# A change to a kernel

A Trainium2 kernel in raw Bass for eight cores. Each change is traced through the code before it is run; then its result is given, and at the end why.

## The inputs

From the reference program:

~~~python
D_MODEL = 1024
BATCH = 8
SEQ = 2048
DEPTH = 1
D_CONV = D_MODEL // 2
CONV_WIDTH = 3
N_HEADS = 8
N_KV_HEADS = 2
HEAD_DIM = 64
D_ATTN = N_HEADS * HEAD_DIM
IDX_HEADS = 8
IDX_DIM = 64
TOPK_MAX = 256
Q_BLOCK = 128
N_BRANCH = 2
D_FF = 4 * D_MODEL
LN_EPS = 1e-5
ALPHA = (2 * DEPTH) ** 0.25
BETA = (8 * DEPTH) ** -0.25
IN_SIZES = (D_CONV, D_CONV, D_CONV,
            N_HEADS * HEAD_DIM, N_KV_HEADS * HEAD_DIM, N_KV_HEADS * HEAD_DIM,
            IDX_HEADS * IDX_DIM, IDX_DIM, IDX_HEADS,
            N_BRANCH * D_MODEL)
D_IN = sum(IN_SIZES)
def setup_inputs(seed: int = 0) -> dict:
    key = jax.random.key(seed)
    ks = jax.random.split(key, 16)
    f32 = jnp.float32
    nrm = lambda k, shape, scale: jax.random.normal(k, shape, f32) * scale
    x = jax.random.normal(ks[0], (BATCH, SEQ, D_MODEL), f32)
    w_in = nrm(ks[1], (DEPTH, D_MODEL, D_IN), D_MODEL ** -0.5)
    conv_w = nrm(ks[2], (DEPTH, CONV_WIDTH, D_CONV), CONV_WIDTH ** -0.5)
    idx_k_norm_g = 1.0 + nrm(ks[3], (DEPTH, IDX_DIM), 0.02)
    idx_k_norm_b = nrm(ks[4], (DEPTH, IDX_DIM), 0.02)
    w_branch = nrm(ks[5], (DEPTH, N_BRANCH, D_CONV, D_MODEL), BETA * D_CONV ** -0.5)
    w_o = nrm(ks[6], (DEPTH, D_MODEL, D_MODEL), BETA * D_MODEL ** -0.5)
    ln1_g = 1.0 + nrm(ks[7], (DEPTH, D_MODEL), 0.02)
    ln1_b = nrm(ks[8], (DEPTH, D_MODEL), 0.02)
    w_up = nrm(ks[9], (DEPTH, D_MODEL, D_FF), BETA * D_MODEL ** -0.5)
    w_down = nrm(ks[10], (DEPTH, D_FF, D_MODEL), BETA * D_FF ** -0.5)
    ln2_g = 1.0 + nrm(ks[11], (DEPTH, D_MODEL), 0.02)
    ln2_b = nrm(ks[12], (DEPTH, D_MODEL), 0.02)
    return {"x": x, "w_in": w_in, "conv_w": conv_w,
            "idx_k_norm_g": idx_k_norm_g, "idx_k_norm_b": idx_k_norm_b,
            "w_branch": w_branch, "w_o": w_o, "ln1_g": ln1_g, "ln1_b": ln1_b,
            "w_up": w_up, "w_down": w_down, "ln2_g": ln2_g, "ln2_b": ln2_b}
~~~

## The kernel

This version passes the check below. Parts that the changes do not touch are left out, as marked.

~~~python
import numpy as np
import ml_dtypes
import concourse.bass as bass
import concourse.mybir as mybir
from concourse.bass_utils import run_bass_kernel_spmd
F32 = mybir.dt.float32
BF16 = mybir.dt.bfloat16
ALU = mybir.AluOpType
AF = mybir.ActivationFunctionType
AX = mybir.AxisListType
S = 2048
D = 1024
NT = S // 128
NCH = D // 128
D_IN = 4936
DFF = 4096
NF = DFF // 128
ALPHA = 2.0 ** 0.25
LN_EPS = 1e-5
TOPK = 256
NIT = 10
NEG = -1.0e30
MASKNEG = -30000.0
PAIRS = 7
RELUS = 8
C_B, C_C, C_U, C_Q, C_K, C_V, C_QI, C_KI, C_WI, C_GA, C_GB = 0, 512, 1024, 1536, 2048, 2176, 2304, 2816, 2880, 2888, 3912
KB = 1024
class Signal:
    def __init__(self, nc, name, counts):
        self.title = name
        self.sem = nc.alloc_semaphore(name)
        self.count = 0
        self.known = name in counts
        self.counts = counts.setdefault(name, {})
    def on(self, event, by=1):
        self.count += by
        self.counts[event] = self.count
        return self.sem, by
    def name(self, event):
        self.counts[event] = self.count
    def at(self, event):
        if self.known and event not in self.counts and min([x for x in event if isinstance(x, int)], default=0) >= 0:
            raise KeyError((self.title, event))
        return self.sem, self.counts.get(event, 0)
    def all(self, events):
        return self.sem, max(self.at(e)[1] for e in events)
    def now(self):
        return self.sem, self.count
class Engine:
    def __init__(self, eng):
        self.eng = eng
        self.passed = {}
    def wait_ge(self, sem, count):
        if count > self.passed.get(sem.num, 0):
            self.passed[sem.num] = count
            self.eng.wait_ge(sem, count)
class Bank:
    def __init__(self, psum, number, before):
        self.f32 = psum[:, number * 512:(number + 1) * 512]
        self.bf16 = self.f32.bitcast(BF16)
        self.number = number
        self.before = before
        self.freed = []
    def free(self, signal, event):
        self.freed.append((signal.title, event))
class Banks:
    def __init__(self, nc, released, planned):
        self.psum = nc.alloc_psum_tensor("psum", [128, 4096], F32)
        self.planned = planned
        self.groups = {}
        self.latest = {}
        self.released = released
    def take(self, group):
        b = self.planned[group]
        before = self.latest.get(b)
        self.latest[b] = group
        self.groups[group] = Bank(self.psum, b, self.released.get(before, ()))
        return self.groups[group]
    def of(self, group):
        return self.groups[group]
def ix_cols(i, kc):
    return min(512, 128 * (i + 1) - kc * 512)
def at_cols(m, j):
    return 512 * (m + 1) - max(512 * m, 128 * j)
def n_kc(i):
    return (128 * (i + 1) + 511) // 512
IX = [(i, kc, h) for i in range(2, NT) for kc in range(n_kc(i)) for h in range(8)]
IX_AT = {x: n for n, x in enumerate(IX)}
AT = [(m, hp, j) for m in range(4) for hp in range(4) for j in range(4 * m + 4)]
AT_AT = {x: n for n, x in enumerate(AT)}
def at_all(kind, ms):
    return [(kind, m, hp, j) for m in ms for hp in range(4) for j in range(4 * m + 4)]
def ixa_all(m):
    return [("ixa",) + x for x in IX if x[0] // 4 == m]
def merge_all(kinds, ms=range(4)):
    return [(kind, dc, m) for kind in kinds for m in ms for dc in range(NCH)]
def ym_all():
    return [("ym", m, hp) for m in range(4) for hp in range(4)]
def proj_all():
    return [(kind, j, 3) for kind in ("qi", "q") for j in range(4)] + [("k", 3), ("v", 3)]
def before(table, n, back):
    return table[n - back] if n >= back else (n - back,)
def proj_units(m):
    tiles = range(4 * m, 4 * m + 4)
    units = [("x", t) for t in tiles]
    if m < 3:
        units += [("xl", t + 4) for t in tiles]
    units += [("ki", m)] + [("qi", j, m) for j in range(4)] + [("kn", m), ("kit", m)]
    return units + [("q", j, m) for j in range(4)] + [("k", m), ("v", m)]
def index_units(p):
    units = []
    for i in (2 * p, 2 * p + 1):
        units.append(("dw", i))
        for kc in range(n_kc(i)):
            units += [("ixa", i, kc, h) for h in range(8)] + [("ixb", i, kc, h) for h in range(8)] + [("ixe", i, kc)]
        units.append(("range", i))
    return units
def bisect_units(p):
    units = []
    for it in range(NIT):
        units += [("bis", 2 * p, it), ("bis", 2 * p + 1, it)]
    for i in (2 * p, 2 * p + 1):
        units += [("mask", i)] + [("mk", i, j0) for j0 in range(0, i + 1, 8)]
    return units
def attention_units(m):
    units = []
    for hp in range(4):
        for j in range(4 * m + 4):
            units += [("sc", m, hp, j), ("pv", m, hp, j)]
        units += [("nrm", m, hp, 0), ("nrm", m, hp, 1), ("rcp", m, hp), ("ym", m, hp)]
    return units
def conv_units():
    units = [("cw", 0), ("cw", 1)]
    for j in range(4):
        for m in range(4):
            units += [("cc", j, m), ("cu", j, m), ("cb", j, m)]
        if j < 2:
            units.append(("cw", j + 2))
    return units
def merge_units(m):
    units = [("ya", m)]
    for dc in range(NCH):
        units += [("ga", dc, m), ("gb", dc, m), ("pp", dc, m)]
    return units
def norm_units(tiles):
    units = []
    for t in tiles:
        units += [("wo", t), ("ln", t), ("lh", t), ("nb", t), ("hT", t)]
        if t + 3 < NT:
            units.append(("xr", t + 3))
    return units
# ... lines 152 to 174 left out
    def __init__(self, engine, unit, us, after, take, frees, lag):
        self.engine, self.unit, self.us, self.after = engine, unit, us, after
        self.take, self.frees, self.lag = take, frees, lag
def mm(n):
    return n / 2400 + 0.004
def act_us(n):
    return 0.17 + n / 1200
def dve_us(n):
    return 0.16 + n / 960
def evict_us(n, packed=1):
    return act_us(n), 0.16 + n / (960 * packed)
def parts_of(u):
    kind = u[0]
    out = []
    def all_on(engine, units):
        return [(engine, x) for x in units]
    def part(engine, us, after=(), take=(), frees=(), lag=0.0):
        out.append(Part(engine, u, us, [a for a in after if min([x for x in a[1] if isinstance(x, int)], default=0) >= 0], take, frees, lag))
    if kind == "const":
# ... lines 194 to 211 left out
    elif kind in ("qi", "q", "k", "v"):
        m = u[-1]
        part("pe", 8 * mm(512), [("any", ("x", 4 * m + t)) for t in range(4)] + [("pool", ("xl", 3)) if kind == "qi" else ("pool", ("load", "w_q"))], take=[u])
        after = [("pe", u)]
# ... lines 216 to 221 left out
        part("any", (0.8, 1.0) if kind == "v" else evict_us(512), after, frees=[u])
    elif u == ("load", "w_q"):
        part("pool", 10.0, lag=6.0)
    elif kind == "dw":
        i = u[1]
        part("pool", 1.92, [("dve", ("ki", i // 4)), ("pe", ("ixb", i - 2, n_kc(i - 2) - 1, 7) if i >= 4 else ("ixb", -1))])
    elif kind == "ixa":
        _, i, kc, h = u
        n, m = ix_cols(i, kc), i // 4
        part("pe", mm(n), [("any", ("kit", kc)), ("any", ("qi", h // 2, m))], take=[u])
        part("any", evict_us(n), [("pe", u), ("pe", ("ixb",) + before(IX, IX_AT[i, kc, h], RELUS))], frees=[u])
    elif kind == "ixb":
        _, i, kc, h = u
        after = [("any", ("ixa", i, kc, h)), ("pool", ("dw", i))]
        if h > 0:
            after.append(("pe", ("ixb", i, kc, h - 1)))
        part("pe", mm(ix_cols(i, kc)), after, take=[("sacc", i, kc)] if h == 0 else [])
    elif kind == "ixe":
        _, i, kc = u
        after = [("pe", ("ixb", i, kc, 7))]
# ... lines 242 to 250 left out
        _, i, it = u
        n = 128 * (i + 1)
        after = [("pool", ("bis", i, it - 1)), ("dve", ("range", i))]
# ... lines 254 to 258 left out
        part("dve", 0.3 + 0.6 * 0.128 * (u[1] + 1), [("pool", ("bis", u[1], NIT - 1))])
    elif kind == "mk":
        _, i, j0 = u
        m, nb = i // 4, min(8, i + 1 - j0)
        part("pe", nb * 0.06, [("dve", ("mask", i))], take=[u])
        part("any", evict_us(128 * nb, 2), [("pe", u)] + (all_on("pe", at_all("sc", [m - 2])) if m > 1 else []), frees=[u])
    elif kind == "sc":
        _, m, hp, j = u
        n = at_cols(m, j)
        after = [("any", ("q", hp, m)), ("any", ("k", j // 4)), ("dve", ("const",))]
        for i in range(max(2, 4 * m), 4 * m + 4):
            after += [("any", ("mk", i, j0)) for j0 in range(0, i + 1, 8)]
        part("pe", 4 * mm(n), after, take=[u + (0,), u + (1,)])
        part("act", 2 * act_us(n), [("pe", u), ("pe", ("pv",) + before(AT, AT_AT[m, hp, j], 4))], frees=[u + (0,), u + (1,)])
    elif kind == "pv":
        _, m, hp, j = u
        after = [("act", ("sc", m, hp, j)), ("any", ("v", j // 4))]
        if j > 0:
            after.append(("pe", ("pv", m, hp, j - 1)))
        part("pe", 2 * mm(at_cols(m, j)), after, take=[("acc", m, hp, 0), ("acc", m, hp, 1)] if j == 0 else [])
    elif kind == "nrm":
        _, m, hp, g = u
        n = 4 * m + hp
        after = [("pe", ("pv", m, hp, 4 * m + 3)), ("sp", ("nrm", (n - 2) // 4, (n - 2) % 4, g)), ("dve", ("ym", (n - 2) // 4, (n - 2) % 4))]
        part("any", evict_us(512), after, frees=[("acc", m, hp, g)])
        part("sp", 0.1, [("any", u), ("dve", ("rcp", (n - 2) // 4, (n - 2) % 4))], lag=2.2)
# ... lines 285 to 292 left out
    elif kind in ("cc", "cu", "cb"):
# ... lines 294 to 301 left out
            part("act", 0.72, [("dve", u), ("dve", ("cb",) + last)])
        else:
            part("dve", 2.2, [("pe", u), ("act", ("cu", j, m)), ("sp", ("cb", (n - 2) // 4, (n - 2) % 4))], frees=[u])
            part("sp", 0.1, [("dve", u)], lag=2.5)
    elif u == ("load", "w_g"):
        part("pool", 3.6, all_on("dve", [("mask", i) for i in range(2, NT)]), lag=22.0)
    elif u == ("load", "w_p"):
        part("pool", 2.7, [("pool", ("load", "w_g"))] + [("pe", ("mk", i, j0)) for i in (14, 15) for j0 in (0, 8)] + [("pe", ("ixb", 15, 3, 7))], lag=14.0)
    elif u == ("load", "w_o"):
        part("pool", 2.0, all_on("pe", at_all("sc", [3])), lag=14.0)
        part("sp", 0.2, all_on("pe", at_all("pv", [3])), lag=5.0)
    elif kind == "ya":
        m = u[1]
        part("sp", 0.1, [("sp", ("cb", j, x)) for j in range(4) for x in range(m + 1)] + all_on("pe", merge_all(["pp"], [m - 2]) if m > 1 else ixa_all(2) + ixa_all(3)), lag=3.5)
    elif kind in ("ga", "gb"):
        dc, m = u[1:]
        n = 8 * m + dc
        part("pe", 8 * mm(512), [("pool", ("load", "w_g"))], take=[u])
        part("act", act_us(512), [("pe", u), ("dve", ("pp", (n - 2) % 8, (n - 2) // 8) if n > 1 else ("pp", -1)), ("pe", ("ixb", 15, 3, 7))], frees=[u])
# ... lines 321 to 324 left out
        after = [("pe", u), ("act", ("ga", dc, m)), ("act", ("gb", dc, m)), ("pool", ("pp", (n - 2) % 8, (n - 2) // 8) if n > 1 else ("pp", -1))]
# ... lines 326 to 358 left out
        _, g, f = u
# ... lines 360 to 367 left out
        _, g, t = u
# ... lines 369 to 381 left out
URGENT = ("bis", "mask", "mk", "range", "ixe", "nrm", "rcp", "ym", "dw")
EARLY = ("const", "xl", "x", "ki", "kn", "kit", "qi", "q", "k", "v", "ixa", "ixb", "sc", "pv", "cc", "cu", "cb", "mk")
def banks_for(group):
    kind = group[0]
    if kind == "acc":
        return (6, 7)
    if kind == "sacc":
        return (5,)
    if kind in ("wo", "hT", "up", "down") or (kind in ("ga", "gb", "pp") and group[2] > 0):
        return tuple(range(8))
    return tuple(range(5))
# ... lines 393 to 472 left out
    def choose(groups, bank_free, now):
        taken = []
        for g in groups:
            usable = [b for b in banks_for(g) if bank_free[b] <= now and b not in taken]
            if not usable:
                return None
            taken.append(min(usable, key=lambda b: bank_free[b]))
        return taken
class Ctx:
    pass
def declare(nc, counts, released, plan):
# ... lines 484 to 486 left out
    def din(name, shape, dt=F32):
        return nc.dram_tensor(name, list(shape), dt, kind="ExternalInput").ap()
# ... lines 489 to 505 left out
    k.out_d = nc.dram_tensor("out", [S, D], F32, kind="ExternalOutput").ap()
    k.h_scr = nc.dram_tensor("h_scr", [S, D], F32, kind="Internal").ap()
    k.y_scr = nc.dram_tensor("y_scr", [128, 4, S], BF16, kind="Internal").ap()
    k.r_scr = nc.dram_tensor("r_scr", [2, 2, 512], F32, kind="Internal").ap()
# ... lines 510 to 514 left out
    nc.alloc_sbuf_tensor("slab", [128, int(nc.sbuf_usable_end) - base - 64], mybir.dt.uint8)
    def at(offset, name, shape, dt):
        t = nc.alloc_sbuf_tensor_at(name, [128] + list(shape), dt, offset=base + int(offset))
        return t[tuple(slice(None) for _ in range(len(shape) + 1))]
    k.ident = at(0, "ident", [128], BF16)
# ... lines 520 to 527 left out
    k.sm = [[at(2304 + 256 * (2 * i + e), "tk%d%d" % (i, e), [64], F32) for e in range(2)] for i in range(2)]
# ... lines 529 to 538 left out
    k.kT = at(58 * KB, "kT", [S], BF16)
    k.V = [at((62 + 4 * g) * KB, "V%d" % g, [NT, 128], BF16) for g in range(2)]
    k.y_bT = [at((70 + 4 * m) * KB, "y_bT%d" % m, [4, 512], BF16) for m in range(4)]
    k.maskT = [at((86 + 12 * i) * KB, "maskT%d" % i, [12 + 4 * i, 512], BF16) for i in range(2)]
    k.score = [at((114 + 8 * i) * KB, "score%d" % i, [S], F32) for i in range(4)]
    k.xb = [at((114 + 8 * i + 6) * KB, "xb%d" % i, [D], BF16) for i in range(4)]
    k.junk = [at((146 + 4 * e) * KB, "junk%d" % e, [S], BF16) for e in range(2)]
    k.rtmp = [at((154 + i) * KB, "rtmp%d" % i, [512], BF16) for i in range(8)]
    k.dw = [at((162 + 2 * i) * KB, "dw%d" % i, [8, 128], BF16) for i in range(2)]
    k.ptile = [at((166 + i) * KB, "pt%d" % i, [512], BF16) for i in range(8)]
    k.yt = [[at((174 + 4 * i + 2 * g) * KB, "yt%d%d" % (i, g), [512], F32) for g in range(2)] for i in range(2)]
    k.rcb = [at((182 + 2 * i) * KB, "rcb%d" % i, [512], F32) for i in range(2)]
    k.w_qi = at(186 * KB, "w_qi", [NCH, 512], BF16)
    k.w_q = at(194 * KB, "w_q", [NCH, 512], BF16)
    k.w_k = at(202 * KB, "w_k", [NCH, 128], BF16)
    k.w_v = at(204 * KB, "w_v", [NCH, 128], BF16)
    k.w_kw = at(206 * KB, "w_kw", [NCH, 72], BF16)
    k.w_cv = [[at((186 + 6 * i + 2 * s) * KB, "w_cv%d%d" % (i, s), [NCH, 128], BF16) for s in range(3)] for i in range(2)]
    k.c_sb = at(198 * KB, "c_sb", [512], F32)
# ... lines 558 to 577 left out
    k.ps = Banks(nc, released, plan.bank)
    k.signals = {}
    def signal(name):
        k.signals[name] = Signal(nc, name, counts)
        return k.signals[name]
# ... lines 583 to 601 left out
    def by(unit):
        return k.dve_done if plan.who.get(unit) == "dve" else k.act_done
    k.by = by
    return k
def pe_program(k, units):
    nc, ps, by = k.nc, k.ps, k.by
    pe = Engine(nc.tensor)
    done, act, dve, pool = k.pe_done, k.act_done, k.dve_done, k.pool_done
    def bank(group):
        b = ps.take(group)
        for signal, event in b.before:
            pe.wait_ge(*k.signals[signal].at(event))
        return b
    def project(group, p, w, x, rows, n=NCH):
        for c in range(n):
            i = nc.tensor.matmul(p, w(c), x[:, c, rows], start=(c == 0), stop=(c == n - 1))
        i.then_inc(*done.on(group))
    for u in units:
        kind = u[0]
# ... lines 621 to 646 left out
        elif kind in ("qi", "q", "k"):
# ... lines 648 to 650 left out
            for t in range(4 * m, 4 * m + 4):
                pe.wait_ge(*by(("x", t)).at(("x", t)))
            if kind == "k":
                project(u, b.f32, lambda c: k.w_k[:, c, :], k.xT, slice(m * 512, (m + 1) * 512))
# ... lines 655 to 657 left out
        elif kind == "v":
# ... lines 659 to 661 left out
            for t in range(4 * m, 4 * m + 4):
                pe.wait_ge(*by(("x", t)).at(("x", t)))
                for c in range(NCH):
                    i = nc.tensor.matmul(b.f32[:, (t % 4) * 128:(t % 4 + 1) * 128], k.xT[:, c, t * 128:(t + 1) * 128], k.w_v[:, c, :],
                                         start=(c == 0), stop=(c == NCH - 1))
            i.then_inc(*done.on(u))
        elif kind == "ixa":
            _, i_, kc, h = u
            n, m, e2 = ix_cols(i_, kc), i_ // 4, h % 2
            b = bank(u)
            pe.wait_ge(*by(("kit", kc)).at(("kit", kc)))
            pe.wait_ge(*by(("qi", h // 2, m)).at(("qi", h // 2, m)))
            nc.tensor.matmul(b.f32[:, 0:n], k.qiT[m % 2][64 * e2:64 * e2 + 64, h // 2, (i_ % 4) * 128:(i_ % 4 + 1) * 128],
                             k.kiT2[64 * e2:64 * e2 + 64, kc * 512:kc * 512 + n], start=True, stop=True).then_inc(*done.on(u))
        elif kind == "ixb":
            _, i_, kc, h = u
# ... lines 678 to 681 left out
            pe.wait_ge(*pool.at(("dw", i_)))
            pe.wait_ge(*by(a).at(a))
            nc.tensor.matmul(ps.of(("sacc", i_, kc)).f32[:, 0:n], k.dw[i_ % 2][:, h, :], k.rtmp[IX_AT[i_, kc, h] % RELUS][:, 0:n],
                             start=(h == 0), stop=(h == 7)).then_inc(*done.on(u))
# ... lines 686 to 693 left out
        elif kind == "sc":
            _, m, hp, j = u
            n = at_cols(m, j)
            c0 = 512 - n
            banks = [bank(u + (g,)) for g in range(2)]
            pe.wait_ge(*by(("q", hp, m)).at(("q", hp, m)))
            pe.wait_ge(*by(("k", j // 4)).at(("k", j // 4)))
            for g in range(2):
                nc.tensor.matmul(banks[g].f32[:, 0:n], k.kT[64 * g:64 * g + 64, j * 128:(j + 1) * 128], k.qT[m][64 * g:64 * g + 64, hp, c0:512],
                                 start=True, stop=False)
            for i_ in range(max(2, 4 * m), 4 * m + 4):
                for j0 in range(0, i_ + 1, 8):
                    pe.wait_ge(*by(("mk", i_, j0)).at(("mk", i_, j0)))
            if m == 0:
                pe.wait_ge(*dve.at(("mask0",)))
            for g in range(2):
                nc.tensor.matmul(banks[g].f32[:, 0:n], k.ident, k.maskT[m % 2][:, j, c0:512], start=False, stop=True).then_inc(*done.on(u + (g,)))
            done.name(u)
        elif kind == "pv":
            _, m, hp, j = u
            n = at_cols(m, j)
            if j == 0:
                for g in range(2):
                    bank(("acc", m, hp, g))
            pe.wait_ge(*by(("v", j // 4)).at(("v", j // 4)))
            for g in range(2):
                pe.wait_ge(*act.at(("exp", m, hp, j, g)))
                nc.tensor.matmul(ps.of(("acc", m, hp, g)).f32[:, 512 - n:512], k.V[g][:, j, :], k.ptile[2 * (AT_AT[m, hp, j] % 4) + g][:, 0:n],
                                 start=(j == 0), stop=(j == 4 * m + 3)).then_inc(*done.on(u + (g,)))
            done.name(u)
        elif kind in ("cc", "cu", "cb"):
            j, m = u[1:]
            b = bank(u)
            w = k.w_cv[j % 2][("cc", "cu", "cb").index(kind)]
            pe.wait_ge(*k.cv_in[j % 2].at(("in", j)))
            project(u, b.f32, lambda c: w[:, c, :], k.xT, slice(m * 512, (m + 1) * 512))
        elif kind in ("ga", "gb"):
# ... lines 731 to 765 left out
        elif kind == "up":
# ... lines 767 to 770 left out
            for t in range(4 * g, 4 * g + 4):
                pe.wait_ge(*by(("hT", t)).at(("hT", t)))
            project(u, b.f32, lambda c: k.wup[n % 4][:, c, (f % 4) * 128:(f % 4 + 1) * 128], k.hT[g], slice(0, 512))
        elif kind == "down":
# ... lines 775 to 784 left out
def act_program(k, units):
    nc, ps, by = k.nc, k.ps, k.by
    act = Engine(nc.scalar)
    done, pe, dve, pool = k.act_done, k.pe_done, k.dve_done, k.pool_done
    for u in units:
        kind = u[0]
# ... lines 791 to 800 left out
        elif kind in ("qi", "q"):
# ... lines 802 to 805 left out
            elif kind == "q" and m == 3:
                act.wait_ge(*pe.all(at_all("sc", [0])))
            nc.scalar.copy(out=(k.qiT[m % 2] if kind == "qi" else k.qT[m])[:, j, :], in_=ps.of(u).f32).then_inc(*done.on(u))
            ps.of(u).free(done, u)
        elif kind == "k":
# ... lines 811 to 822 left out
        elif kind == "ixa":
            _, i_, kc, h = u
            n, r = ix_cols(i_, kc), IX_AT[i_, kc, h]
            act.wait_ge(*pe.at(u))
            act.wait_ge(*pe.at(("ixb",) + before(IX, r, RELUS)))
            nc.scalar.activation(out=k.rtmp[r % RELUS][:, 0:n], in_=ps.of(u).f32[:, 0:n], func=AF.Relu).then_inc(*done.on(u))
            ps.of(u).free(done, u)
        elif kind == "bis":
# ... lines 831 to 834 left out
            if it == 0:
                act.wait_ge(*dve.at(("tab", i_)))
                if i_ > 3:
                    act.wait_ge(*pe.all([("mk", i_ - 2, j0) for j0 in range(0, i_ - 1, 8)]))
            else:
                act.wait_ge(*pool.at(("mid", i_, it - 1)))
            act.wait_ge(*done.now())
            nc.scalar.activation(out=k.junk[0][:, 0:n], in_=k.score[2 * (p % 2)][:, 0:n], func=AF.Sign, bias=sm[:, 8:9], scale=1.0,
                                 accum_out=sm[:, 36 + it:37 + it]).then_inc(*done.on(("cnt", i_, it)))
        elif kind == "mk":
            _, i_, j0 = u
            m, off, nb = i_ // 4, i_ % 4 * 128, min(8, i_ + 1 - j0)
            act.wait_ge(*pe.at(u))
            if m > 1:
                act.wait_ge(*pe.all(at_all("sc", [m - 2])))
            nc.scalar.copy(out=k.maskT[m % 2][:, j0:j0 + nb, off:off + 128],
                           in_=ps.of(u).bf16[:, 0:nb * 128].rearrange("p (j t) -> p j t", j=nb)).then_inc(*done.on(u))
            ps.of(u).free(done, u)
        elif kind == "sc":
            _, m, hp, j = u
            n, a = at_cols(m, j), AT_AT[m, hp, j]
            for g in range(2):
                act.wait_ge(*pe.at(u + (g,)))
                act.wait_ge(*pe.at(("pv",) + before(AT, a, 4) + (g,)))
                nc.scalar.activation(out=k.ptile[2 * (a % 4) + g][:, 0:n], in_=ps.of(u + (g,)).f32[:, 0:n], func=AF.Exp, scale=0.125).then_inc(*done.on(("exp", m, hp, j, g)))
                ps.of(u + (g,)).free(done, ("exp", m, hp, j, g))
        elif kind == "nrm":
            _, m, hp, g = u
            n = 4 * m + hp
            b = ps.of(("acc", m, hp, g))
            act.wait_ge(*pe.at(("pv", m, hp, 4 * m + 3, g)))
            act.wait_ge(*dve.at(("ym", (n - 2) // 4, (n - 2) % 4)))
            act.wait_ge(*k.dens_in[n % 2][g].at(("in", n - 2)))
            nc.scalar.copy(out=k.yt[n % 2][g], in_=b.f32).then_inc(*done.on(u))
# ... lines 869 to 876 left out
        elif kind == "cu":
# ... lines 878 to 880 left out
            act.wait_ge(*dve.at(("cb", (n - 1) // 4, (n - 1) % 4)))
            nc.scalar.activation(out=k.cacc, in_=k.vpad[:, 2:514], func=AF.Identity, scale=k.convw[:, j * 3 + 2:j * 3 + 3]).then_inc(*done.on(("tap", j, m)))
        elif kind in ("ga", "gb"):
            dc, m = u[1:]
# ... lines 885 to 888 left out
            if n < 2:
                act.wait_ge(*pe.at(("ixb", 15, 3, 7)))
            nc.scalar.activation(out=k.sg[s][n % 2], in_=ps.of(u).f32, func=AF.Tanh, scale=0.5).then_inc(*done.on(u))
            ps.of(u).free(done, u)
        elif kind == "ln":
# ... lines 894 to 898 left out
            act.wait_ge(*dve.all(ym_all()))
            nc.scalar.activation(out=k.nn[t % 3], in_=k.xr[t % 3], func=AF.Identity, bias=mv[:, 4:5], scale=mv[:, 2:3]).then_inc(*done.on(u))
        elif kind == "nb":
            t = u[1]
# ... lines 903 to 931 left out
def dve_program(k, units):
    nc, ps, by = k.nc, k.ps, k.by
    v = Engine(nc.vector)
    done, pe, act, pool = k.dve_done, k.pe_done, k.act_done, k.pool_done
    def stats(r, st, mv, name, t, before):
        for q in range(2):
            v.wait_ge(*done.at(("res" + name, t, q)))
            nc.vector.bn_stats(out=st[:, q * 6:(q + 1) * 6], in_=r[:, q * 512:(q + 1) * 512]).then_inc(*done.on(("st" + name, t)))
        v.wait_ge(*done.now())
        v.wait_ge(*act.at(before))
        nc.vector.bn_aggr(out=mv[:, 0:2], in_=st[:, 0:12]).then_inc(*done.on(("var" + name, t)))
    def scaled_mean(mv, name, t):
        v.wait_ge(*pool.at(("rstd" + name, t)))
        nc.vector.scalar_tensor_tensor(out=mv[:, 4:5], in0=mv[:, 0:1], scalar=-1.0, in1=mv[:, 2:3], op0=ALU.mult,
                                       op1=ALU.mult).then_inc(*done.on(("nmr" + name, t)))
    def residual(t, name, alpha, banks, loaded):
        r = k.xr[t % 3]
        for half in range(2):
            b = ps.of(banks + (half,))
            v.wait_ge(*pe.at(banks + (half,)))
            v.wait_ge(*loaded)
            nc.vector.scalar_tensor_tensor(out=r[:, half * 512:(half + 1) * 512], in0=r[:, half * 512:(half + 1) * 512], scalar=alpha,
                                           in1=b.f32, op0=ALU.mult, op1=ALU.add).then_inc(*done.on(("res" + name, t, half)))
            b.free(done, ("res" + name, t, half))
    for u in units:
        kind = u[0]
# ... lines 958 to 963 left out
                nc.vector.tensor_copy(out=k.maskT[0][:, j, 128 * j:128 * j + 128], in_=k.triT).then_inc(*done.on(("mask0",)))
# ... lines 965 to 1001 left out
        elif kind in ("qi", "q"):
# ... lines 1003 to 1008 left out
            nc.vector.tensor_copy(out=(k.qiT[m % 2] if kind == "qi" else k.qT[m])[:, j, :], in_=ps.of(u).f32).then_inc(*done.on(u))
# ... lines 1010 to 1030 left out
        elif kind == "ixe":
# ... lines 1032 to 1046 left out
            if nd > 0:
                nc.vector.tensor_scalar(out=sc[:, 0:nd], in0=b.f32[:, 0:nd], scalar1=0.0, scalar2=NEG, op0=ALU.add, op1=ALU.max,
                                        accum_out=sm[:, kc:kc + 1]).then_inc(*done.on(u))
            if nd < n:
                nc.vector.tensor_tensor(out=sc[:, nd:n], in0=b.f32[:, nd:n], in1=k.negtri, op=ALU.add).then_inc(*done.on(u))
            b.free(done, u)
        elif kind == "range":
# ... lines 1054 to 1058 left out
            for kc in range(n_kc(i_)):
                v.wait_ge(*done.at(("ixe", i_, kc)))
            nc.vector.tensor_reduce(out=sm[:, parts:parts + 1], in_=sc[:, 128 * i_:128 * i_ + 128], axis=AX.X, op=ALU.max).then_inc(*done.on(("top", i_)))
            nc.vector.tensor_reduce(out=sm[:, 6:7], in_=sc[:, 0:TOPK], axis=AX.X, op=ALU.min).then_inc(*done.on(("lo", i_)))
            v.wait_ge(*done.now())
            nc.vector.tensor_reduce(out=sm[:, 5:6], in_=sm[:, 0:parts + 1], axis=AX.X, op=ALU.max).then_inc(*done.on(("hi", i_)))
            v.wait_ge(*done.now())
            nc.vector.tensor_tensor(out=sm[:, 7:8], in0=sm[:, 5:6], in1=sm[:, 6:7], op=ALU.subtract).then_inc(*done.on(("R", i_)))
            v.wait_ge(*done.now())
            nc.vector.tensor_scalar(out=sm[:, 16:36], in0=k.pow2, scalar1=sm[:, 7:8], scalar2=None, op0=ALU.mult).then_inc(*done.on(("tab", i_)))
            nc.vector.scalar_tensor_tensor(out=sm[:, 8:9], in0=sm[:, 7:8], scalar=0.5 if e else -0.5, in1=sm[:, 6:7], op0=ALU.mult,
                                           op1=ALU.add if e else ALU.subtract).then_inc(*done.on(("tab", i_)))
        elif kind == "bis":
# ... lines 1072 to 1075 left out
            if it == 0:
                v.wait_ge(*done.at(("tab", i_)))
                if i_ > 3:
                    v.wait_ge(*pe.all([("mk", i_ - 2, j0) for j0 in range(0, i_ - 1, 8)]))
            else:
                v.wait_ge(*pool.at(("mid", i_, it - 1)))
                v.wait_ge(*done.at(("cnt", i_, it - 1)))
            nc.vector.tensor_scalar(out=k.junk[1][:, 0:n], in0=k.score[2 * (p % 2) + 1][:, 0:n], scalar1=sm[:, 8:9], scalar2=0.0,
                                    op0=ALU.is_ge, op1=ALU.add, accum_out=sm[:, 36 + it:37 + it]).then_inc(*done.on(("cnt", i_, it)))
        elif kind == "mask":
            i_ = u[1]
            p, e = i_ // 2, i_ % 2
            n = 128 * (i_ + 1)
            v.wait_ge(*pool.at(("tau", i_)))
            if e == 0:
                v.wait_ge(*act.at(("cnt", i_, NIT - 1)))
            else:
                v.wait_ge(*done.at(("cnt", i_, NIT - 1)))
            nc.vector.tensor_scalar(out=k.junk[e][:, 0:n], in0=k.score[2 * (p % 2) + e][:, 0:n], scalar1=k.sm[p % 2][e][:, 10:11], scalar2=MASKNEG,
                                    op0=ALU.is_lt, op1=ALU.mult).then_inc(*done.on(u))
        elif kind == "mk":
            _, i_, j0 = u
            m, off, nb = i_ // 4, i_ % 4 * 128, min(8, i_ + 1 - j0)
            v.wait_ge(*pe.at(u))
            if m > 1:
                v.wait_ge(*pe.all(at_all("sc", [m - 2])))
            nc.vector.tensor_copy(out=k.maskT[m % 2][:, j0:j0 + nb, off:off + 128],
                                  in_=ps.of(u).bf16[:, 0:nb * 128].rearrange("p (j t) -> p j t", j=nb)).then_inc(*done.on(u))
            ps.of(u).free(done, u)
        elif kind == "nrm":
            _, m, hp, g = u
            n = 4 * m + hp
            b = ps.of(("acc", m, hp, g))
            v.wait_ge(*pe.at(("pv", m, hp, 4 * m + 3, g)))
            v.wait_ge(*done.at(("ym", (n - 2) // 4, (n - 2) % 4)))
            v.wait_ge(*k.dens_in[n % 2][g].at(("in", n - 2)))
# ... lines 1112 to 1119 left out
        elif kind == "ym":
# ... lines 1121 to 1123 left out
            for g in range(2):
                half, a = slice(64 * g, 64 * g + 64), ("nrm", m, hp, g)
                v.wait_ge(*by(a).at(a))
                nc.vector.tensor_tensor(out=k.y_bT[m][half, hp, :], in0=k.yt[n % 2][g][half, :], in1=k.rcb[n % 2][half, :], op=ALU.mult).then_inc(*done.on(u))
        elif kind == "cc":
            j, m = u[1:]
# ... lines 1130 to 1134 left out
        elif kind == "cu":
# ... lines 1136 to 1144 left out
            v.wait_ge(*pe.at(u))
            v.wait_ge(*by(("cc", j, m)).at(("cc", j, m)))
            nc.vector.tensor_tensor(out=k.vpad[:, 2:514], in0=ps.of(u).f32, in1=k.c_sb, op=ALU.mult).then_inc(*done.on(u))
            ps.of(u).free(done, u)
# ... lines 1149 to 1217 left out
def pool_program(k, units):
    nc = k.nc
    p = Engine(nc.gpsimd)
    done, pe, act, dve = k.pool_done, k.pe_done, k.act_done, k.dve_done
    def load_in(name, dst, col0, ncols):
        nc.gpsimd.dma_start(out=dst, in_=k.w_in_v[:, :, col0:col0 + ncols]).then_inc(*k.w_in_s[name].on("in", 16))
    def rstd(mean_var, var_out, out, eps, event):
        nc.gpsimd.tensor_scalar(out=var_out, in0=mean_var, scalar1=eps, scalar2=None, op0=ALU.add).then_inc(*done.on(event))
        p.wait_ge(*done.now())
        p.wait_ge(*dve.at(("half",)))
        nc.gpsimd.tensor_tensor(out=out, in0=var_out, in1=k.half[:, 0:out.shape[-1]], op=ALU.pow).then_inc(*done.on(event))
    for u in units:
        kind = u[0]
# ... lines 1231 to 1250 left out
        elif kind == "dw":
            i_ = u[1]
            p.wait_ge(*dve.at(("wi", i_ // 4)))
            if i_ >= 4:
                p.wait_ge(*pe.at(("ixb", i_ - 2, n_kc(i_ - 2) - 1, 7)))
            nc.gpsimd.tensor_tensor(out=k.dw[i_ % 2], in0=k.ident.unsqueeze(1).broadcast_to([128, 8, 128]), in1=k.wi[:, i_, :].unsqueeze(2).broadcast_to([128, 8, 128]),
                                    op=ALU.mult).then_inc(*done.on(u))
        elif kind == "bis":
            _, i_, it = u
# ... lines 1260 to 1266 left out
            p.wait_ge(*(dve if e else act).at(("cnt", i_, it)))
            nc.gpsimd.tensor_scalar(out=tq, in0=cnt, scalar1=thr, scalar2=1.0, op0=ALU.subtract, op1=ALU.min).then_inc(*done.on(("tq", i_, it)))
            p.wait_ge(*done.now())
            nc.gpsimd.tensor_scalar(out=tq, in0=tq, scalar1=0.0, scalar2=r2, op0=ALU.max, op1=ALU.mult).then_inc(*done.on(("tr", i_, it)))
            p.wait_ge(*done.now())
            nc.gpsimd.tensor_tensor(out=mid, in0=npl, in1=tq, op=ALU.add if e else ALU.subtract).then_inc(*done.on(("mid", i_, it)))
            if it == NIT - 1:
                p.wait_ge(*done.now())
                nc.gpsimd.tensor_tensor(out=sm[:, 10:11], in0=mid, in1=r1, op=ALU.subtract if e else ALU.add).then_inc(*done.on(("tau", i_)))
                if e == 0:
                    p.wait_ge(*done.now())
                    nc.gpsimd.tensor_scalar(out=sm[:, 10:11], in0=sm[:, 10:11], scalar1=-1.0, scalar2=0.0, op0=ALU.mult, op1=ALU.add).then_inc(*done.on(("tau", i_)))
        elif kind == "cw":
            j = u[1]
# ... lines 1281 to 1284 left out
            for s, c0 in enumerate((C_C, C_U, C_B)):
                nc.gpsimd.dma_start(out=k.w_cv[j % 2][s], in_=k.w_in_v[:, :, c0 + j * 128:c0 + (j + 1) * 128]).then_inc(*k.cv_in[j % 2].on(("in", j), 16))
        elif u == ("load", "w_g"):
            p.wait_ge(*dve.all([("mask", i) for i in range(2, NT)]))
            for s, c0 in enumerate((C_GA, C_GB)):
                for half in range(2):
                    nc.gpsimd.dma_start(out=k.w_g[s][:, :, half * 512:(half + 1) * 512], in_=k.w_in_v[:, :, c0 + half * 512:c0 + half * 512 + 512]).then_inc(*k.w_in_s["w_g%d" % s].on("in", 16))
        elif u == ("load", "w_p"):
            p.wait_ge(*pe.all([("mk", i, j0) for i in (14, 15) for j0 in (0, 8)]))
            p.wait_ge(*pe.at(("ixb", 15, 3, 7)))
            nc.gpsimd.dma_start(out=k.w_p[0], in_=k.w_br_d[0].rearrange("(k p) n -> p k n", p=128)).then_inc(*k.w_in_s["w_p0"].on("in", 16))
            for g in range(2):
                nc.gpsimd.dma_start(out=k.w_p[1][64 * g:64 * g + 64], in_=k.w_br_d[1][256 * g:256 * g + 256].rearrange("(h p) n -> p h n", p=64)).then_inc(*k.w_in_s["w_p1"].on("in", 16))
        elif u == ("load", "w_o"):
            p.wait_ge(*pe.all(at_all("sc", [3])))
            for q in range(2):
                nc.gpsimd.dma_start(out=k.w_o[:, 4 * q:4 * q + 4, :], in_=k.w_o_v[:, 4 * q:4 * q + 4, :]).then_inc(*k.w_in_s["w_o"].on("in", 16))
        elif kind == "wup":
            n = u[1]
            fq = n % 8
            if n < 4:
                p.wait_ge(*pe.all(merge_all(["ga", "gb"])))
            else:
                p.wait_ge(*pe.all([("up", (n - 4) // 8, (n - 4) % 8 * 4 + x) for x in range(4)]))
# ... lines 1309 to 1318 left out
        elif kind == "pp":
# ... lines 1320 to 1325 left out
            if m == 3:
                p.wait_ge(*pe.all(at_all("sc", [3])))
            nc.gpsimd.tensor_tensor(out=k.mT[m][:, dc, :], in0=k.tm[0][n % 2], in1=k.tm[1][n % 2], op=ALU.add).then_inc(*done.on(u))
        elif kind in ("ln", "l2"):
# ... lines 1330 to 1340 left out
    nc, by = k.nc, k.by
# ... lines 1342 to 1344 left out
        kind = u[0]
# ... lines 1346 to 1405 left out
def walk(counts, released, plan):
    nc = bass.Bass("TRN2", target_bir_lowering=False)
    k = declare(nc, counts, released, plan)
    pe_program(k, plan.order["pe"])
    act_program(k, plan.order["act"])
    dve_program(k, plan.order["dve"])
    pool_program(k, plan.order["pool"])
    sp_program(k, plan.order["sp"])
    released.update({g: tuple(b.freed) for g, b in k.ps.groups.items()})
    return nc
def build_program():
    counts, released, plan = {}, {}, Plan()
    walk(counts, released, plan)
    return walk(counts, released, plan)
def _host_consts():
    ident = np.eye(128, dtype=np.float32).astype(ml_dtypes.bfloat16)
    tri = np.triu(np.ones((128, 128), dtype=np.float32)).T
    negtri = np.where(tri > 0, 0.0, NEG).astype(np.float32)
    k = np.arange(NIT)
    p2 = np.concatenate([2.0 ** -(k + 2.0), 2.0 * 2.0 ** -(k + 2.0)]).astype(np.float32)
    pow2 = np.ascontiguousarray(np.broadcast_to(p2[None, :], (128, 2 * NIT))).astype(np.float32)
    tri_t = np.where(tri.T > 0, 0.0, MASKNEG).astype(ml_dtypes.bfloat16)
    return ident, negtri, tri_t, pow2
def _bcast(v, n=128):
    v = np.asarray(v, dtype=np.float32).reshape(1, -1)
    return np.ascontiguousarray(np.broadcast_to(v, (n, v.shape[1])))
def make_in_maps(inputs, cores):
    ident, negtri, tri_t, pow2 = _host_consts()
# ... lines 1434 to 1457 left out
def kernel(**inputs):
    nc = build_program()
    in_maps = make_in_maps(inputs, list(range(8)))
    res = run_bass_kernel_spmd(nc, in_maps, core_ids=list(range(8)))
    out = np.stack([np.asarray(r["out"], dtype=np.float32) for r in res.results], axis=0)
    return out
~~~

## The check

Each version is built for the chip and then run in the instruction-level simulator with its race detector on. The run must end, and the outputs must be finite and agree with the reference within bounds. A version can fail by a data race, a semaphore race, a deadlock, NaN or inf, wrong values, a read of memory that it has not written, or a refusal by the build. The simulator fills memory that was never written with NaN and refuses most reads of bytes that still belong to an earlier tile.

## Change 1, to the kernel above

~~~diff
--- before.py
+++ after.py
@@ -21,6 +21,7 @@
 NIT = 10
 NEG = -1.0e30
 MASKNEG = -30000.0
+KEEP = 3.0e38
 PAIRS = 7
 RELUS = 8
 C_B, C_C, C_U, C_Q, C_K, C_V, C_QI, C_KI, C_WI, C_GA, C_GB = 0, 512, 1024, 1536, 2048, 2176, 2304, 2816, 2880, 2888, 3912
@@ -78,6 +79,7 @@
         return self.groups[group]
     def of(self, group):
         return self.groups[group]
+CLIPPED = (3,)
 def ix_cols(i, kc):
     return min(512, 128 * (i + 1) - kc * 512)
 def at_cols(m, j):
@@ -228,7 +230,7 @@
     elif kind == "ixa":
         _, i, kc, h = u
         n, m = ix_cols(i, kc), i // 4
-        part("pe", mm(n), [("any", ("kit", kc)), ("any", ("qi", h // 2, m))], take=[u])
+        part("pe", mm(n), [("any", ("kit", kc)), ("any", ("qi", h // 2, m)), ("pe", ("ixb",) + before(IX, IX_AT[i, kc, h], RELUS))], take=[u])
         part("any", evict_us(n), [("pe", u), ("pe", ("ixb",) + before(IX, IX_AT[i, kc, h], RELUS))], frees=[u])
     elif kind == "ixb":
         _, i, kc, h = u
@@ -265,14 +267,17 @@
     elif kind == "sc":
         _, m, hp, j = u
         n = at_cols(m, j)
-        after = [("any", ("q", hp, m)), ("any", ("k", j // 4)), ("dve", ("const",))]
-        for i in range(max(2, 4 * m), 4 * m + 4):
-            after += [("any", ("mk", i, j0)) for j0 in range(0, i + 1, 8)]
-        part("pe", 4 * mm(n), after, take=[u + (0,), u + (1,)])
+        after = [("any", ("q", hp, m)), ("any", ("k", j // 4)), ("dve", ("const",)), ("pe", ("pv",) + before(AT, AT_AT[m, hp, j], 4))]
+        masked = [("any", ("mk", i, j0)) for i in range(max(2, 4 * m), 4 * m + 4) for j0 in range(0, i + 1, 8)]
+        if m in CLIPPED:
+            part("dve", 0.2 + n / 960, [("act", u)] + masked)
+        else:
+            after += masked
+        part("pe", (2 if m in CLIPPED else 4) * mm(n), after, take=[u + (0,), u + (1,)])
         part("act", 2 * act_us(n), [("pe", u), ("pe", ("pv",) + before(AT, AT_AT[m, hp, j], 4))], frees=[u + (0,), u + (1,)])
     elif kind == "pv":
         _, m, hp, j = u
-        after = [("act", ("sc", m, hp, j)), ("any", ("v", j // 4))]
+        after = [("dve" if m in CLIPPED else "act", ("sc", m, hp, j)), ("any", ("v", j // 4))]
         if j > 0:
             after.append(("pe", ("pv", m, hp, j - 1)))
         part("pe", 2 * mm(at_cols(m, j)), after, take=[("acc", m, hp, 0), ("acc", m, hp, 1)] if j == 0 else [])
@@ -308,7 +313,7 @@
     elif u == ("load", "w_p"):
         part("pool", 2.7, [("pool", ("load", "w_g"))] + [("pe", ("mk", i, j0)) for i in (14, 15) for j0 in (0, 8)] + [("pe", ("ixb", 15, 3, 7))], lag=14.0)
     elif u == ("load", "w_o"):
-        part("pool", 2.0, all_on("pe", at_all("sc", [3])), lag=14.0)
+        part("pool", 2.0, all_on("dve", at_all("sc", [3])), lag=14.0)
         part("sp", 0.2, all_on("pe", at_all("pv", [3])), lag=5.0)
     elif kind == "ya":
         m = u[1]
@@ -545,7 +550,7 @@
     k.junk = [at((146 + 4 * e) * KB, "junk%d" % e, [S], BF16) for e in range(2)]
     k.rtmp = [at((154 + i) * KB, "rtmp%d" % i, [512], BF16) for i in range(8)]
     k.dw = [at((162 + 2 * i) * KB, "dw%d" % i, [8, 128], BF16) for i in range(2)]
-    k.ptile = [at((166 + i) * KB, "pt%d" % i, [512], BF16) for i in range(8)]
+    k.ptile = at(166 * KB, "ptile", [4, 2, 512], BF16)
     k.yt = [[at((174 + 4 * i + 2 * g) * KB, "yt%d%d" % (i, g), [512], F32) for g in range(2)] for i in range(2)]
     k.rcb = [at((182 + 2 * i) * KB, "rcb%d" % i, [512], F32) for i in range(2)]
     k.w_qi = at(186 * KB, "w_qi", [NCH, 512], BF16)
@@ -700,14 +705,15 @@
             pe.wait_ge(*by(("k", j // 4)).at(("k", j // 4)))
             for g in range(2):
                 nc.tensor.matmul(banks[g].f32[:, 0:n], k.kT[64 * g:64 * g + 64, j * 128:(j + 1) * 128], k.qT[m][64 * g:64 * g + 64, hp, c0:512],
-                                 start=True, stop=False)
-            for i_ in range(max(2, 4 * m), 4 * m + 4):
-                for j0 in range(0, i_ + 1, 8):
-                    pe.wait_ge(*by(("mk", i_, j0)).at(("mk", i_, j0)))
-            if m == 0:
-                pe.wait_ge(*dve.at(("mask0",)))
-            for g in range(2):
-                nc.tensor.matmul(banks[g].f32[:, 0:n], k.ident, k.maskT[m % 2][:, j, c0:512], start=False, stop=True).then_inc(*done.on(u + (g,)))
+                                 start=True, stop=m in CLIPPED).then_inc(*done.on(u + (g,)))
+            if m not in CLIPPED:
+                for i_ in range(max(2, 4 * m), 4 * m + 4):
+                    for j0 in range(0, i_ + 1, 8):
+                        pe.wait_ge(*by(("mk", i_, j0)).at(("mk", i_, j0)))
+                if m == 0:
+                    pe.wait_ge(*dve.at(("mask0",)))
+                for g in range(2):
+                    nc.tensor.matmul(banks[g].f32[:, 0:n], k.ident, k.maskT[m % 2][:, j, c0:512], start=False, stop=True).then_inc(*done.on(u + (g,)))
             done.name(u)
         elif kind == "pv":
             _, m, hp, j = u
@@ -717,8 +723,8 @@
                     bank(("acc", m, hp, g))
             pe.wait_ge(*by(("v", j // 4)).at(("v", j // 4)))
             for g in range(2):
-                pe.wait_ge(*act.at(("exp", m, hp, j, g)))
-                nc.tensor.matmul(ps.of(("acc", m, hp, g)).f32[:, 512 - n:512], k.V[g][:, j, :], k.ptile[2 * (AT_AT[m, hp, j] % 4) + g][:, 0:n],
+                pe.wait_ge(*(dve.at(("sc", m, hp, j)) if m in CLIPPED else act.at(("exp", m, hp, j, g))))
+                nc.tensor.matmul(ps.of(("acc", m, hp, g)).f32[:, 512 - n:512], k.V[g][:, j, :], k.ptile[:, AT_AT[m, hp, j] % 4, g, 0:n],
                                  start=(j == 0), stop=(j == 4 * m + 3)).then_inc(*done.on(u + (g,)))
             done.name(u)
         elif kind in ("cc", "cu", "cb"):
@@ -856,7 +862,7 @@
             for g in range(2):
                 act.wait_ge(*pe.at(u + (g,)))
                 act.wait_ge(*pe.at(("pv",) + before(AT, a, 4) + (g,)))
-                nc.scalar.activation(out=k.ptile[2 * (a % 4) + g][:, 0:n], in_=ps.of(u + (g,)).f32[:, 0:n], func=AF.Exp, scale=0.125).then_inc(*done.on(("exp", m, hp, j, g)))
+                nc.scalar.activation(out=k.ptile[:, a % 4, g, 0:n], in_=ps.of(u + (g,)).f32[:, 0:n], func=AF.Exp, scale=0.125).then_inc(*done.on(("exp", m, hp, j, g)))
                 ps.of(u + (g,)).free(done, ("exp", m, hp, j, g))
         elif kind == "nrm":
             _, m, hp, g = u
@@ -1091,8 +1097,18 @@
                 v.wait_ge(*act.at(("cnt", i_, NIT - 1)))
             else:
                 v.wait_ge(*done.at(("cnt", i_, NIT - 1)))
-            nc.vector.tensor_scalar(out=k.junk[e][:, 0:n], in0=k.score[2 * (p % 2) + e][:, 0:n], scalar1=k.sm[p % 2][e][:, 10:11], scalar2=MASKNEG,
-                                    op0=ALU.is_lt, op1=ALU.mult).then_inc(*done.on(u))
+            kept = i_ // 4 in CLIPPED
+            nc.vector.tensor_scalar(out=k.junk[e][:, 0:n], in0=k.score[2 * (p % 2) + e][:, 0:n], scalar1=k.sm[p % 2][e][:, 10:11], scalar2=KEEP if kept else MASKNEG,
+                                    op0=ALU.is_ge if kept else ALU.is_lt, op1=ALU.mult).then_inc(*done.on(u))
+        elif kind == "sc":
+            _, m, hp, j = u
+            n = at_cols(m, j)
+            pt = k.ptile[:, AT_AT[m, hp, j] % 4, :, 0:n]
+            for i_ in range(4 * m, 4 * m + 4):
+                for j0 in range(0, i_ + 1, 8):
+                    v.wait_ge(*by(("mk", i_, j0)).at(("mk", i_, j0)))
+            v.wait_ge(*act.at(("exp", m, hp, j, 1)))
+            nc.vector.tensor_tensor(out=pt, in0=pt, in1=k.maskT[m % 2][:, j, 512 - n:512].unsqueeze(1).broadcast_to([128, 2, n]), op=ALU.min).then_inc(*done.on(u))
         elif kind == "mk":
             _, i_, j0 = u
             m, off, nb = i_ // 4, i_ % 4 * 128, min(8, i_ + 1 - j0)
@@ -1296,7 +1312,7 @@
             for g in range(2):
                 nc.gpsimd.dma_start(out=k.w_p[1][64 * g:64 * g + 64], in_=k.w_br_d[1][256 * g:256 * g + 256].rearrange("(h p) n -> p h n", p=64)).then_inc(*k.w_in_s["w_p1"].on("in", 16))
         elif u == ("load", "w_o"):
-            p.wait_ge(*pe.all(at_all("sc", [3])))
+            p.wait_ge(*dve.all(at_all("sc", [3])))
             for q in range(2):
                 nc.gpsimd.dma_start(out=k.w_o[:, 4 * q:4 * q + 4, :], in_=k.w_o_v[:, 4 * q:4 * q + 4, :]).then_inc(*k.w_in_s["w_o"].on("in", 16))
         elif kind == "wup":
~~~

### Trace

1. Hunks in order.
 - `KEEP = 3.0e38` and `CLIPPED = (3,)`: constants.
 - `ixa` plan: the PE part gains an order edge on the `ixb` eight back.
 - `sc` plan: for m=3 the mask edges move to a new DVE part and PE cost halves; for every m a PE edge on `pv` four back is added; `pv` follows DVE for m=3.
 - `("load","w_o")` plan and program: waits DVE `sc` 3 instead of PE `sc` 3.
 - `k.ptile`: one [4,2,512] tile at 166 KB.
 - PE `sc`: the score matmul increments; the mask matmul and `mk` waits run only for m<3.
 - PE `pv` and ACT `sc`: new indexing; `pv` waits DVE for m=3.
 - DVE `mask`: `is_ge`×KEEP for i_ 12..15.
 - DVE `sc`: new in-place `min` on ptile with maskT[1].

2. Space and layout. The old tiles were eight of 512 bf16, 1 KiB each, from 166 KB to 174 KB. The new tile is 4·2·512·2 = 8192 bytes at the same base. Old index `2 * (a % 4) + g` starts at byte 1024·(2s+g); new `[:, s, g]` starts at 2048·s+1024·g. For s=3, g=1 both give 7168. `yt` still starts at 174 KB. No byte moves.

3. Semaphore counts on PE `sc`, m<3. Each matmul of the first loop now calls `done.on(u + (g,))`, and the second loop calls it again. Is the event left at the early count? From count c: first loop writes c+1 and c+2, then the second overwrites `self.counts[event]` with c+3 and c+4; `done.name(u)` gives c+4. So ACT's `pe.at(u + (0,))` waits c+3, the finished mask matmul. The first walk returns 0 for unknown events, and the second uses the full table. Matmuls complete in program order according to the Trainium skill's TensorE page, so the counts rise in step.

4. Semaphore counts, m=3. One matmul per g with `stop=m in CLIPPED`, start=True: c+1, c+2. Each bank is a complete group of n columns, at most 512. The first `sc` (3,0,0) has n=512; j=13 has at_cols = 2048−1664 = 384; j=15 has 128. ACT reads columns 0:n, exactly those written. Banks are freed by the `exp` events as before, and `bank()` still waits on `b.before`.

5. Mask values. For i_=12, `score >= tau` gives 1 or 0, times 3.0e38. Does bf16 overflow? Its largest finite value is about 3.39e38, so the stored value is finite, near 3e38. Comparison `is_ge` is the exact complement of the old `is_lt` on finite scores. Future keys on the diagonal block carry `k.negtri` (−1e30) and fall under tau, giving 0. The `mk` instruction on PE is in left-out lines; its output is read through `.bf16`, so it moves bf16 data, and even with an identity product 3e38·1 plus zeros stays finite. The fp32 immediate is legal for `tensor_scalar`.

6. Does `min` equal the old mask? Exp results are positive: min(exp, 3e38) = exp and min(exp, 0) = 0. The old path gave exp(0.125·(s−30000)) = 0 for dropped keys. Scores before exp are moderate, so unmasked exp does not overflow. `pv` accumulates the clipped tile, so any sum taken from it is clipped too. Values agree.

7. Columns of the new read. `k.maskT[m % 2][:, j, 512 - n:512]` is [128,n], unsqueezed and broadcast to [128,2,n]; pt is [128,2,n]. The old matmul read `c0:512` with c0=512−n, the same. For j=14, columns 256:512 belong to i_=14 and 15, both writing j 8..i_ through the j0=8 `mk`. For j=15 only i_=15 is read. For j=0 all four blocks wrote it. Nothing unwritten is read.

8. Order around DVE `sc`. It waits all eight `mk` of i_=12..15 through `by`, then `exp` g=1. Does g=0 follow? ACT increments g=0 before g=1 on one semaphore, and g=1's count includes both. In-place operands match element for element. `pv` waits `dve.at(("sc", m, hp, j))` before either read. Reuse of slot s by AT entry a waits `pv` of a−4 for that g, and that `pv` had waited the DVE write; so write-after-write and write-after-read close. For a at m=3's first tiles, a−4 lies in m=2 with the ACT path, and the same `pv` wait holds.

9. maskT[1] before and after. `mk` of m=3 waits `pe.all(at_all("sc", [1]))`, and m=1 still reads through PE, with the name at the last matmul. Afterwards `w_o` (8·1024·2 = 16 KiB, the size of maskT[1]) waits `dve.all(at_all("sc", [3]))`, moved correctly.

10. One wait stayed: pool `pp` with m==3 waits PE `sc` 3 before writing `k.mT[m]`, whose address is in left-out lines. If it shared maskT[1], would DVE reads be exposed? The pool adds products of the merge of block 3, which needs y_bT[3]; that comes from `ym`(3,hp), after `nrm`, after `pv`(3,hp,15), after DVE `sc`. The data chain orders the write, though the PE `pp` wait itself is in a left-out range. PE-only operands kT and qT remain covered by PE `sc`.

11. Deadlock. PE `sc` of m=3 can now precede `mk`. The new program waits, DVE on `mk` and `exp`, and PE on DVE, all have plan edges: `[("act", u)] + masked` and the changed `pv` after. The PE `sc` edge on `pv` four back keeps PE from filling banks that ACT cannot empty: ACT's exp waits exactly that `pv`. First trips filter out: before(AT,0,4) gives (−4,), dropped by `min(...) >= 0`. For `ixa`, entry 8 waits `ixb` entry 0, which stands earlier in the unit list. The scheduler's loop is left out, but no cycle appears.

12. Engine legality. `tensor_tensor` with two SBUF bf16 inputs starting at partition 0 is a normal VectorE form, both in one quadrant, so the hang condition on the VectorE page does not arise. GpSimd is not involved and no PSUM operand enters.

13. Weighing: no fault follows from the printed lines. The riskiest access is the DVE in-place `min` on ptile beside ACT's writes and PE's reads; the `exp` g=1 wait and the `pv` wait on DVE close it. Residual doubt lies in the unseen overlays and scheduler. The forecast is a pass.

Verdict before the run: it passes the check (chance of passing: 84 in 100).

### Result

The version passed the check. It also gave the right result on a Trainium2 chip.

## Why change 1 passed

A near version read memory that it had not written, or went out of bounds:

~~~text
RuntimeError: Attempt to read data for sbuf tensor pt2_103 (id: 67) accessed memory that's potentially conflicting with
  - pt0_104 (line 522, 
~~~

From that version to this one:

~~~diff
--- before.py
+++ after.py
@@ -551,6 +551,5 @@
     k.rtmp = [at((154 + i) * KB, "rtmp%d" % i, [512], BF16) for i in range(8)]
     k.dw = [at((162 + 2 * i) * KB, "dw%d" % i, [8, 128], BF16) for i in range(2)]
-    k.pt2 = at(166 * KB, "pt2", [4, 2, 512], BF16)
-    k.ptile = [at((166 + i) * KB, "pt%d" % i, [512], BF16) for i in range(8)]
+    k.ptile = at(166 * KB, "ptile", [4, 2, 512], BF16)
     k.yt = [[at((174 + 4 * i + 2 * g) * KB, "yt%d%d" % (i, g), [512], F32) for g in range(2)] for i in range(2)]
     k.rcb = [at((182 + 2 * i) * KB, "rcb%d" % i, [512], F32) for i in range(2)]
@@ -726,5 +725,5 @@
             for g in range(2):
                 pe.wait_ge(*(dve.at(("sc", m, hp, j)) if m in CLIPPED else act.at(("exp", m, hp, j, g))))
-                nc.tensor.matmul(ps.of(("acc", m, hp, g)).f32[:, 512 - n:512], k.V[g][:, j, :], k.ptile[2 * (AT_AT[m, hp, j] % 4) + g][:, 0:n],
+                nc.tensor.matmul(ps.of(("acc", m, hp, g)).f32[:, 512 - n:512], k.V[g][:, j, :], k.ptile[:, AT_AT[m, hp, j] % 4, g, 0:n],
                                  start=(j == 0), stop=(j == 4 * m + 3)).then_inc(*done.on(u + (g,)))
             done.name(u)
@@ -864,5 +863,5 @@
                 act.wait_ge(*pe.at(u + (g,)))
                 act.wait_ge(*pe.at(("pv",) + before(AT, a, 4) + (g,)))
-                nc.scalar.activation(out=k.ptile[2 * (a % 4) + g][:, 0:n], in_=ps.of(u + (g,)).f32[:, 0:n], func=AF.Exp, scale=0.125).then_inc(*done.on(("exp", m, hp, j, g)))
+                nc.scalar.activation(out=k.ptile[:, a % 4, g, 0:n], in_=ps.of(u + (g,)).f32[:, 0:n], func=AF.Exp, scale=0.125).then_inc(*done.on(("exp", m, hp, j, g)))
                 ps.of(u + (g,)).free(done, ("exp", m, hp, j, g))
         elif kind == "nrm":
@@ -1105,5 +1104,5 @@
             _, m, hp, j = u
             n = at_cols(m, j)
-            pt = k.pt2[:, AT_AT[m, hp, j] % 4, :, 0:n]
+            pt = k.ptile[:, AT_AT[m, hp, j] % 4, :, 0:n]
             for i_ in range(4 * m, 4 * m + 4):
                 for j0 in range(0, i_ + 1, 8):
~~~

The new access most likely to break is the DVE in-place `op=ALU.min` over both heads of one slot. ACT writes that slot as `k.ptile[:, a % 4, g, 0:n]`, and PE reads it. All three now go through a single tensor, `k.ptile = at(166 * KB, "ptile", [4, 2, 512], BF16)`.

The near version placed two names on the same 8 KiB: `pt2` at 166 KB and the eight `pt%d` tiles from 166 KB. ACT wrote, for example, `pt0`, and DVE read through `pt2`. The message refuses exactly that: a read for `pt2_103` conflicting with `pt0_104`. The rule comes from the message and the checker: for most reads, the `tensor_tensor` here among them, bytes last written under one tensor's name may not be read under another's, even at equal addresses. The hunks replace every `pt%d` access with a slice of the one tensor, so no second name remains for the exponentials.

Order is kept by `v.wait_ge(*act.at(("exp", m, hp, j, 1)))` before the `min`, by `dve.at(("sc", m, hp, j))` before the `pv` matmuls, and by ACT's wait on the `pv` four entries back before a slot is rewritten. Values hold because the exponentials are positive and the mask is 0 or about 3e38, still finite in bf16.

The trace in hindsight. Step 8 decided the order of the accesses, and step 2 showed that no byte moves: slot 3, g=1 starts at 7168 under both layouts. Step 2 checked addresses only; it did not say that writer and reader must share one tensor name, which is what the near version's message turns on. The printed diff does make all of them share it. Steps 5, 9, 10 and 11 touch left-out lines (the `mk` PE code, the addresses of `k.w_o` and `k.mT`, the scheduler). The pass settles for the simulator the doubts over overlays and deadlock, and the run on the chip gave right values.

To carry over. When a change lets another engine view existing SBUF tiles in a wider shape, check that every writer and reader uses the same tensor, since the simulator refuses most reads under one name of bytes last written under another, and that waits order each conflicting pair.
